# A change to a kernel

A Trainium2 kernel in raw Bass. Each change is traced through the code before it is run; then its result is given, and at the end why.

## The inputs

From the reference program:

~~~python
D_MODEL = 1024
BATCH = 1
SEQ = 1024
DEPTH = 1
CTX_LEN = 256
GRID_W = 64
CHUNK = 64
NORM_EPS = 1e-6
GDN_HEADS = 4
GDN_DK = 128
GDN_DV = 128
GDN_QKV = 3 * GDN_HEADS * GDN_DK
GLA_HEADS = 4
GLA_DK = 64
GLA_DV = 128
GLA_RANK = 16
GLA_NORMALIZER = 16.0
D_FF = 2816
SPLITS = (GDN_HEADS * GDN_DK, GDN_HEADS * GDN_DK, GDN_HEADS * GDN_DV, GDN_HEADS * GDN_DV,
          2 * GDN_HEADS, 2 * GDN_HEADS,
          GLA_HEADS * GLA_DK, GLA_HEADS * GLA_DK, GLA_HEADS * GLA_DV, GLA_HEADS * GLA_DV, 2 * GLA_RANK)
D_IN_PROJ = sum(SPLITS)
MIX_WIDTH = GDN_HEADS * GDN_DV + GLA_HEADS * GLA_DV
kernel_name = "hybrid_gdn_gla_prefix_dit"
_drawn_inputs = setup_inputs
def setup_inputs(seed: int = 0) -> dict:
    key = jax.random.key(seed)
    ks = jax.random.split(key, 24)
    n = jax.random.normal
    d = D_MODEL
    dt = jnp.exp(jax.random.uniform(ks[9], (DEPTH, 2, GDN_HEADS), minval=math.log(1e-3), maxval=math.log(0.1)))
    return {
        "x": n(ks[0], (BATCH, SEQ, d), jnp.float32),
        "c": n(ks[1], (BATCH, d), jnp.float32),
        "ctx": n(ks[2], (BATCH, CTX_LEN, d), jnp.float32),
        "c_ctx": n(ks[3], (d,), jnp.float32),
        "w_mod": n(ks[4], (DEPTH, d, 6 * d), jnp.float32) * d ** -0.5,
        "b_mod": n(ks[5], (DEPTH, 6 * d), jnp.float32) * 0.01,
        "norm1": 1.0 + 0.02 * n(ks[6], (DEPTH, d), jnp.float32),
        "w_in": n(ks[7], (DEPTH, d, D_IN_PROJ), jnp.float32) * d ** -0.5,
        "gdn_conv": n(ks[8], (DEPTH, 3, GDN_QKV), jnp.float32) * 3 ** -0.5,
        "gdn_a_log": jnp.log(jax.random.uniform(ks[10], (DEPTH, 2, GDN_HEADS), minval=1.0, maxval=16.0)),
        "gdn_dt_bias": dt + jnp.log(-jnp.expm1(-dt)),
        "gdn_norm": 1.0 + 0.02 * n(ks[11], (DEPTH, GDN_DV), jnp.float32),
        "gla_w_gk": n(ks[12], (DEPTH, 2, GLA_RANK, GLA_HEADS * GLA_DK), jnp.float32) * GLA_RANK ** -0.5,
        "gla_b_gk": 0.1 * n(ks[13], (DEPTH, 2, GLA_HEADS * GLA_DK), jnp.float32),
        "gla_norm": 1.0 + 0.02 * n(ks[14], (DEPTH, GLA_DV), jnp.float32),
        "w_out": n(ks[15], (DEPTH, MIX_WIDTH, d), jnp.float32) * MIX_WIDTH ** -0.5,
        "norm2": 1.0 + 0.02 * n(ks[16], (DEPTH, d), jnp.float32),
        "w_up": n(ks[17], (DEPTH, d, 2 * D_FF), jnp.float32) * d ** -0.5,
        "ffn_conv": n(ks[18], (DEPTH, 3, 3, 2 * D_FF), jnp.float32) / 3.0,
        "ffn_conv_b": 0.01 * n(ks[19], (DEPTH, 2 * D_FF), jnp.float32),
        "w_down": n(ks[20], (DEPTH, D_FF, d), jnp.float32) * D_FF ** -0.5,
        "final_norm": 1.0 + 0.02 * n(ks[21], (d,), jnp.float32),
    }
def setup_inputs(seed=0):
    import zlib
    import numpy as np
    out = dict(_drawn_inputs(seed))
    spreads = {}
    factors = {'b_mod': 3.04,
     'norm1': 3.637,
     'gdn_norm': 22.363,
     'gla_b_gk': 2.762,
     'gla_norm': 25.128,
     'norm2': 14.099,
     'ffn_conv_b': 31.667,
     'final_norm': 7.215}
    for name, (base, spread) in spreads.items():
        noise = np.random.default_rng([zlib.crc32(name.encode()), seed]).standard_normal(out[name].shape)
        drawn = base * np.exp(spread * noise) if base else spread * noise
        out[name] = __import__('jax').numpy.asarray(drawn.astype(out[name].dtype))
    for name, factor in factors.items():
        out[name] = (out[name] * factor).astype(out[name].dtype)
    return out
~~~

## The kernel

This version passes the check below. Parts that the changes do not touch are left out, as marked.

~~~python
from contextlib import ExitStack
import concourse.bass as bass
from concourse import mybir
F32 = mybir.dt.float32
F32R = mybir.dt.float32r
U8 = mybir.dt.uint8
BF16 = mybir.dt.bfloat16
ACT = mybir.ActivationFunctionType
ALU = mybir.AluOpType
AX_X = mybir.AxisListType.X
P = 128
D = 1024
KT = D // P
LAT = 1024
CTX = 256
TOK = LAT + CTX
NL = LAT // P
NC = CTX // P
NT = NL + NC
# ... lines 20 to 24 left out
FT = FF // P
EPS = 1e-6
# ... lines 27 to 62 left out
def program(nc, x, c, ctx, c_ctx, w_mod, b_mod, norm1, w_in, gdn_conv, gdn_a_log, gdn_dt_bias, gdn_norm,
# ... lines 64 to 66 left out
    def place(name, shape, kb, dt=F32):
        return nc.alloc_sbuf_tensor_at(name, shape, dt, offset=BASE + int(kb * 1024))
    es = ExitStack()
    with es:
        sems = []
        def sem(name):
            sems.append(nc.alloc_semaphore(name))
            return sems[-1]
# ... lines 75 to 78 left out
        PS = es.enter_context(nc.psum_tensor("PS", [P, 8, 512], F32))
# ... lines 80 to 99 left out
        epsc = small("epsc", [P, 1])
# ... lines 101 to 118 left out
        rstd = place("rstd", [P, NT], 189.75)
# ... lines 120 to 204 left out
        with nc.Block() as block:
# ... lines 206 to 270 left out
            def _(g):
# ... lines 272 to 288 left out
                for lvl in range(LEVELS):
                    m = 1 << lvl
                    for side in range(2):
                        v = mtmp[:, side * LEVELS + lvl, :].rearrange("p (b h x) -> p b h x", h=2, x=m)[:, :, side, :]
                        lo = m if side == 0 else 0
                        src = ones[:, 0:64].rearrange("p (b x) -> p b x", x=m)
# ... lines 295 to 321 left out
            def _(pe):
# ... lines 323 to 373 left out
                def sums(kind, h):
# ... lines 375 to 442 left out
            def _(a):
# ... lines 444 to 459 left out
                def h_tile(t):
                    u, row = t % 2, t // NL
                    a.wait_ge(s_xt, t + 1)
                    for k in range(4):
                        ev = a.activation(hT[:, k, t * P:(t + 1) * P], PS[:, 4 + 2 * u, k * P:(k + 1) * P], ACT.Identity,
                                          scale=gain[:, row * KT + k:row * KT + k + 1], bias=mods[:, k, row:row + 1])
# ... lines 466 to 506 left out
                def root(kind, h):
                    a.wait_ge(s_css[kind], h + 1)
                    if kind:
                        a.wait_ge(s_qu, h + 1)
                    b = BANK[kind]
                    ev = a.activation(crn[:, 0:LAT], PS[:, b:b + 2, :].rearrange("p a n -> p (a n)"), ACT.Sqrt, bias=epsc[:, :])
                    if kind:
                        ev = a.activation(crn[:, CTX_AT:CO], PS[:, b + 2, 0:CTX], ACT.Sqrt, bias=epsc[:, :])
                        ev.then_inc(s_bank[kind], 1)
                    else:
                        ev.then_inc(s_bank[kind], 1)
# ... lines 518 to 533 left out
            def _(v):
# ... lines 535 to 562 left out
                def h_tile(t):
                    u, row = t % 2, t // NL
# ... lines 565 to 632 left out
                def part(i):
                    g_, kh = divmod(i, 2)
                    v.wait_ge(s_m2[i % 2], 16 * (i // 2) + 16)
                    for k in range(4):
                        kk = 4 * kh + k
                        if kk:
                            v.wait_ge(s_ma, 4 * i + k)
                            v.scalar_tensor_tensor(out=macc[:, g_, :], in0=wm2[i % 2][:, k, :], scalar=scol[:, kk, 0:1], in1=macc[:, g_, :],
                                                   op0=ALU.mult, op1=ALU.add).then_inc(s_ma, 1)
                        else:
                            v.tensor_scalar(macc[:, g_, :], wm2[i % 2][:, k, :], scol[:, kk, 0:1], None, ALU.mult).then_inc(s_ma, 1)
# ... lines 644 to 729 left out
        STEPS_S = 2 + 2 * (BLK - 1)
# ... lines 731 to 784 left out
        with nc.Block() as block:
            @block.sync
            def _(sp):
# ... lines 788 to 798 left out
                def store(m):
                    c, u = ORDER[m], m % 2
                    for d in range(2):
                        sp.wait_ge(s_w[d], m + 1)
                        sp.dma_start(tile_of(w_img, slab(m, d)), heads(Wm[u][d][:, :])).then_inc(s_ws[u], 16)
                    if m >= NC:
                        for d in range(2):
                            sp.wait_ge(s_a[d], m - NC + 1)
                            sp.dma_start(a_dram[c, d], Am[u][d][:, :]).then_inc(s_as[u], 16)
# ... lines 808 to 1108 left out
            def _(a):
# ... lines 1110 to 1204 left out
                def decayed(t, d):
# ... lines 1206 to 1209 left out
                    for h in range(H):
                        kd = a.activation(hs(Kd[d], h), PS[:, 4 * d + 2, h * P:(h + 1) * P], ACT.Identity,
                                          scale=gexp[:, 1, d, m * H + h:m * H + h + 1])
# ... lines 1213 to 1321 left out
            def _(v):
# ... lines 1323 to 1354 left out
                def solve(b, between):
# ... lines 1356 to 1363 left out
                    done = STEPS_S * b + 2
# ... lines 1365 to 1525 left out
        def cols(d, i, lat):
# ... lines 1527 to 1531 left out
        x1_dram = nc.dram_tensor("x1_spill", (LAT, D), F32, kind="Internal").ap()
# ... lines 1533 to 1564 left out
        mrow_dram = nc.dram_tensor("modulation_row", (4 * D,), F32, kind="Internal").ap()
# ... lines 1566 to 1573 left out
        s_5va, s_5vv = sem("h2_by_act"), sem("h2_by_dve")
        s_hh, s_hlp, s_hlv = sem("h2_high"), sem("h2_low_by_pool"), sem("h2_low_by_dve")
        s_6w = [[sem(f"w_up_in{k}{i}") for i in range(2)] for k in range(2)]
        s_6m, s_6c, s_6t, s_6v = two("up_product"), two("up_centre_tap"), two("up_tap_step"), two("up_taps_done")
# ... lines 1578 to 1610 stand in the diff
            return ap.rearrange("p (r c) -> p r c", c=GRID)
        def target(k, f):
            return acc[f % 2][:, :] if k == 0 else act[f][:, :]
        def tap_col(j, k, f):
# ... lines 1615 to 1619 left out
        def borders(gp, d, m, nb):
            v = halves(gp, m)
            e = v[:, :, :, 0, m - 1] if d == 0 else v[:, :, :, 1, 0]
            return e.unsqueeze(3).to_broadcast([P, 2, nb, m])
        with nc.Block() as block:
            @block.sync
            def _(sp):
# ... lines 1627 to 1665 left out
                for t in range(2, NL + 2):
                    if t + 1 < NL:
                        og_row(t + 1)
                    if t == 2:
                        sp.wait_ge(s_md, 1)
                        sp.dma_start(mrow_dram.rearrange("(j n) -> j n", n=512), mrow8[:, :]).then_inc(s_mrs, 16)
                        sp.wait_ge(s_mrs, 16)
                        sp.dma_start(gbc[:, :], mrow_dram[0:D].rearrange("(o n) -> o n", o=1).to_broadcast([P, D])).then_inc(s_gbc, 16)
# ... lines 1674 to 1677 left out
                    sp.dma_start(x1_dram[TORD[t - 2] * P:(TORD[t - 2] + 1) * P, :], xr[t % 2][:, :]).then_inc(s_x1s[t % 2], 16)
# ... lines 1679 to 1684 left out
                        w_pair(1)
                for f in range(2, FT):
                    for k in range(2):
# ... lines 1688 to 1721 stand in the diff
                g.sem_inc(s_lp, 1)
                def k_args(i):
                    for d in range(2):
                        c, at_ = cols(d, i, True)
# ... lines 1726 to 1728 left out
                        g.tensor_tensor(Ek[d][:, :, :], gP[:, d, :, at(last, 1)].to_broadcast([P, 2, P]),
                                        gP[:, d, :, at(at_, P)], ALU.subtract).then_inc(s_da[d], 1)
                def decayed(i):
                    for d in range(2):
                        c, at_ = cols(d, i, True)
# ... lines 1734 to 1764 left out
                def low(f):
                    for k in range(2):
                        g.wait_ge(s_wh[k], f + 1)
                        g.tensor_tensor(wlo[k][f % 2][:, :, :], wu[k][f % 2][:, :, :], whi[k][f % 2][:, :, :],
                                        ALU.subtract).then_inc(s_wl[k], 1)
                def add(t):
                    g.wait_ge(s_xr[t % 2], 16 * (t // 2) + 16)
                    g.wait_ge(s_5x, t + 1)
                    g.tensor_tensor(xr[t % 2][:, :], xr[t % 2][:, :], gy[:, :], ALU.add).then_inc(s_5a, 1)
                def h2_low(t):
                    g.wait_ge(s_hh, t + 1)
                    g.tensor_tensor(h2lo[:, TORD[t], :, :], h2T[:, TORD[t], :, :], h2hi[:, TORD[t], :, :], ALU.subtract).then_inc(s_hlp, 1)
                for t in range(NL):
                    add(t)
# ... lines 1779 to 1783 left out
                def gated(f):
                    g.wait_ge(s_6s, f + 1)
                    g.wait_ge(s_6v[1], f + 1)
                    g.tensor_tensor(act[f][:, :], act[f][:, :], acc[f % 2][:, :], ALU.mult).then_inc(s_6g, 1)
                for f in range(FT - 1):
# ... lines 1789 to 1800 stand in the diff
                    if k0 == 0:
                        if half == 0:
                            pe.wait_ge(s_w4[n % 2], 16 * (n // 2) + 16)
                        if n == 0:
                            pe.wait_ge(s_hr[2 * half], 16)
                        if n or half:
                            pe.wait_ge(s_c4, 2 * n + half)
                    if n == 0 and half == 0 and k0 == 3:
                        pe.wait_ge(s_hr[1], 16)
                    for k in range(k0, k1):
                        mm = pe.matmul(PS[:, 3, :], ws4[n % 2][:, k, :], hL[half][:, k, :],
# ... lines 1812 to 1847 left out
                def body(i, t):
# ... lines 1849 to 1862 left out
                    for d in range(2):
                        pe.wait_ge(s_qe2[d], i + 1)
                        pe.wait_ge(s_s2[d], t + 1)
                        for p in range(2):
                            mm = pe.matmul(PS[:, 4 + d, 2 * p * P:2 * (p + 1) * P], Qe[d][:, p, :],
                                           Sbd[d][:, p, :, :].rearrange("p a n -> p (a n)"), start=(p == 0), stop=(d == 1),
                                           skip_group_check=True)
# ... lines 1870 to 1890 left out
                def project(t, half):
# ... lines 1892 to 1896 left out
                    cols = slice(half * 512, (half + 1) * 512)
# ... lines 1898 to 1939 left out
                def up(f, k, halves_of):
                    u = f % 2
                    b = 4 * u + 2 * k
                    for kk in range(KT):
                        for half in halves_of:
                            pe.matmul(PS[:, b + half, :], whi[k][u][:, kk, :], h2hi[:, 4 * half:4 * half + 4, kk, :], start=(kk == 0), stop=False)
                        for half in halves_of:
                            pe.matmul(PS[:, b + half, :], whi[k][u][:, kk, :], h2lo[:, 4 * half:4 * half + 4, kk, :], start=False, stop=False)
                        for half in halves_of:
                            mm = pe.matmul(PS[:, b + half, :], wlo[k][u][:, kk, :], h2hi[:, 4 * half:4 * half + 4, kk, :],
# ... lines 1950 to 1963 left out
                for f in range(1, FT):
                    for k in range(2):
                        pe.wait_ge(s_wl[k], f + 1)
# ... lines 1967 to 2012 stand in the diff
                def q_factor(d, i):
                    c, at_ = cols(d, i, True)
                    if i:
                        a.wait_ge(s_s2[d], i + NC + 1)
                    a.activation(Eq[d][:, :, :], gP[:, d, :, at(at_, P)], ACT.Exp, scale=1.0 / 16).then_inc(s_de[d], 1)
                def gate_copy(n, half):
                    a.wait_ge(s_m4, 2 * n + half + 1)
                    a.activation(sz[:, 4 * half:4 * half + 4, n, :], PS[:, 3, :].rearrange("p (t x) -> p t x", x=P), ACT.Copy).then_inc(s_c4, 1)
                def k_factor(d, i):
                    a.wait_ge(s_da[d], i + 1)
                    a.activation(Ek[d][:, :, :], Ek[d][:, :, :], ACT.Exp, scale=1.0 / 16).then_inc(s_dk[d], 1)
                def k_copies(t):
                    a.wait_ge(s_t2[1], t + 1)
                    for d in range(2):
                        a.wait_ge(s_t2[d], t + 1)
                        a.activation(Kdt[d][:, :, :].rearrange("p a n -> p (a n)"), PS[:, 2, 2 * d * P:2 * (d + 1) * P], ACT.Copy).then_inc(s_kd2[d], 1)
# ... lines 2029 to 2059 left out
                def centre(k, f):
# ... lines 2061 to 2064 left out
                    a.activation(target(k, f), PS[:, b:b + 2, :].rearrange("p a n -> p (a n)"), ACT.Identity,
                                 scale=tap_col(4, k, f), bias=tap_col(9, k, f)).then_inc(s_6c[k], 1)
# ... lines 2067 to 2088 left out
                def h2_evac(t):
                    a.wait_ge(s_5u, t + 1)
                    a.wait_ge(s_mc, 2)
                    for k in range(4):
                        ev = a.activation(h2T[:, TORD[t], k, :], PS[:, 4, k * P:(k + 1) * P], ACT.Identity,
                                          scale=gain[:, 2 * KT + k:2 * KT + k + 1], bias=mods[:, 3 * KT + k, 0:1])
# ... lines 2095 to 2099 left out
                def second(t):
                    a.wait_ge(s_5a, t + 1)
                    junk = og2[:, 3:5, :].rearrange("p h n -> p (h n)") if t < 5 else osq[:, :, :].rearrange("p h n -> p (h n)")
                    a.activation(junk, xr[t % 2][:, :], ACT.Square,
                                 accum_out=ss2[:, :]).then_inc(s_5z, 1)
                    a.wait_ge(s_5z, t + 1)
                    a.activation(rt2[:, :], ss2[:, :], ACT.Sqrt, scale=1.0 / D, bias=epsc[:, :]).then_inc(s_5rt, 1)
# ... lines 2107 to 2122 left out
                for t in range(NL):
# ... lines 2124 to 2129 left out
                    if t >= 1:
                        second(t - 1)
# ... lines 2132 to 2136 left out
                        high(0)
                h2_evac(NL - 2)
                h2_high(NL - 2)
                second(NL - 1)
# ... lines 2141 to 2161 stand in the diff
                    if f + 2 < FT:
                        high(f + 2)
# ... lines 2164 to 2183 stand in the diff
                    v.wait_ge(s_5q, t + 1)
                    v.tensor_reduce(oss[:, :], (osq if t else osq0)[:, :, :], AX_X, ALU.add).then_inc(s_5s, 1)
                def scaled(t):
                    v.wait_ge(s_5r, t + 1)
                    v.reciprocal(ors[:, :], ort[:, :]).then_inc(s_5i, 1)
# ... lines 2189 to 2191 left out
                    for g_, o in enumerate((ogb[t % 2][:, :], og2[:, TORD[t], :])):
                        y = v.tensor_tensor(ysb[:, g_ * H:(g_ + 1) * H, :], heads(o), bc(ors[:, g_ * H:(g_ + 1) * H], P), ALU.mult)
                    y.then_inc(s_5y, 1)
                def q_args(l, at_):
# ... lines 2196 to 2199 left out
                    v.tensor_tensor(e[:, :, :, 1, :], halves(gf, m)[:, :, :, 1, :], borders(gf, 0, m, nb), ALU.subtract)
                    v.tensor_tensor(e[:, :, :, 0, :], halves(gb, m)[:, :, :, 0, :], borders(gb, 1, m, nb),
                                    ALU.subtract).then_inc(s_lq, 1)
# ... lines 2203 to 2313 left out
                def second(t):
                    v.wait_ge(s_5rt, t + 1)
                    v.reciprocal(rs2[:, :], rt2[:, :]).then_inc(s_5ri, 1)
                    v.wait_ge(s_5ri, t + 1)
                    if t:
                        v.wait_ge(s_5u, t)
                    v.tensor_scalar(xn2[:, :], xr[t % 2][:, :], rs2[:, 0:1], None, ALU.mult).then_inc(s_5n, 1)
# ... lines 2321 to 2362 left out
                second(NL - 1)
                h2_evac(NL - 1)
                v.wait_ge(s_hh, NL)
                v.tensor_tensor(h2lo[:, NL - 1, :, :], h2T[:, NL - 1, :, :], h2hi[:, NL - 1, :, :], ALU.subtract).then_inc(s_hlv, 1)
                def taps(k, f):
# ... lines 2368 to 2371 left out
                    for n, j in enumerate(TAPS):
# ... lines 2373 to 2377 left out
                        tp = v.scalar_tensor_tensor(out=t_[:, r0:r1, c0:c1], in0=up[:, r0 + dr:r1 + dr, c0 + dc:c1 + dc],
                                                    scalar=tap_col(j, k, f), in1=t_[:, r0:r1, c0:c1],
                                                    op0=ALU.mult, op1=ALU.add)
                        tp.then_inc(s_6t[k] if n < len(TAPS) - 1 else s_6v[k], 1)
# ... lines 2382 to 2431 stand in the diff
    import numpy as _np
    import concourse.bacc as _bacc
    from concourse import mybir as _mybir
# ... lines 2435 to 2441 left out
    args.append(nc.dram_tensor("out_0_dram", (1, LAT, D), F32, kind="ExternalOutput").ap())
# ... lines 2443 to 2445 left out
~~~

## The check

Each version is built for the chip and then run in the instruction-level simulator with its race detector on. The run must end, and the outputs must be finite and agree with the reference within bounds. A version can fail by a data race, a semaphore race, a deadlock, NaN or inf, wrong values, a read of memory that it has not written, or a refusal by the build. The simulator fills memory that was never written with NaN and refuses most reads of bytes that still belong to an earlier tile.

## Change 1, to the kernel above

~~~diff
--- before.py
+++ after.py
@@ -1578,33 +1578,64 @@
         s_6s, s_6g = sem("up_silu"), sem("gated_product")
         s_wh, s_wl = [sem(f"w_up_high{k}") for k in range(2)], [sem(f"w_up_low{k}") for k in range(2)]
         NB7 = 4
+        NR7 = 3
         HALF = LAT // 2
         TT = HALF // P
-        STEPS7 = 2 * FT
-        TAIL7 = 3
-        HEAD7 = 3
-        RAW_AT, HI_W_AT = (175, 187, 151, 163), (179, 143, 155, 167)
-        HI_A_AT, LO_A_AT = (183, 147, 159, 171), (185, 149, 161, 173)
-        wr = [place(f"wr{i}", [P, D], RAW_AT[i]) for i in range(NB7)]
-        wrlo = [place(f"wrlo{i}", [P, D], RAW_AT[i], F32R) for i in range(NB7)]
-        wrhi = [place(f"wrhi{i}", [P, D], HI_W_AT[i], F32R) for i in range(NB7)]
-        ahi = [place(f"ahi{i}", [P, HALF], HI_A_AT[i], F32R) for i in range(NB7)]
-        alo = [place(f"alo{i}", [P, HALF], LO_A_AT[i], F32R) for i in range(NB7)]
-        x1b = place("x1b", [P, NL, D], 63)
-        gbc2 = place("gbc2", [P, D], 15)
-        fng = place("fng", [P, D], 19)
-        yb = [place(f"yb{i}", [P, D], (23, 27, 199, 203)[i]) for i in range(TT)]
-        fss = place("fss", [P, NL], 207)
-        frt = place("frt", [P, NL], 207.125)
+        KH = FT // 2
+        PRODUCTS7 = ("A11 B11", "S2 T2", "A12 B21", "S3 T3", "S1 T1", "A22 T4", "S4 B22")
+        STEPS7 = len(PRODUCTS7) * KH
+        TAIL7 = 4
+        HEAD7 = 6
+        STEP_AT = (175, 183, 15, 23)
+        raw7 = [place(f"raw7{i}", [P, HALF], STEP_AT[i]) for i in range(NB7)]
+        rlo7 = [place(f"rlo7{i}", [P, HALF], STEP_AT[i], F32R) for i in range(NB7)]
+        rhi7 = [place(f"rhi7{i}", [P, HALF], STEP_AT[i] + 2, F32R) for i in range(NB7)]
+        ahi7 = [place(f"ahi7{i}", [P, HALF], STEP_AT[i] + 4, F32R) for i in range(NB7)]
+        alo7 = [place(f"alo7{i}", [P, HALF], STEP_AT[i] + 6, F32R) for i in range(NB7)]
+        as7 = [place(f"as7{i}", [P, HALF], STEP_AT[i] + 6) for i in range(NB7)]
+        t3 = [place(f"t3{j}", [P, HALF], 63 + 2 * j) for j in range(KH)]
+        r2 = [place(f"r2{i}", [P, HALF], (93, 203, 205)[i]) for i in range(NR7)]
+        xq = place("xq", [P, TT, HALF], 85)
+        gbc2 = place("gbc2", [P, D], 199)
+        y10, y01, y11, y00 = [place(f"y7{n}", [P, TT, HALF], 143 + 8 * i) for i, n in enumerate(("10", "01", "11", "00"))]
+        m7 = place("m7", [P, TT, HALF], 63)
+        fng = place("fng", [P, D], 71)
+        sqj = place("sqj", [P, HALF], 75)
+        fsa = place("fsa", [P, NL], 207)
+        fsb = place("fsb", [P, NL], 207.0625)
+        fea = place("fea", [P, NL], 207.125)
+        frt = place("frt", [P, NL], 207.1875)
         frs = place("frs", [P, NL], 207.25)
-        s_7w = [sem(f"w_down_row_in{i}") for i in range(NB7)]
+        def at7(s):
+            return s // KH, s % KH, s % NB7
+        def raw_loads7(s):
+            return 16 * sum((1, 3, 1, 0, 2, 2, 1)[q // KH] for q in range(s % NB7, s + 1, NB7))
+        def tok_half(f, i):
+            return act[f][:, i * HALF:(i + 1) * HALF]
+        def a_of(s):
+            p, j, u = at7(s)
+            if p == 3:
+                return as7[u][:, :]
+            return tok_half(j + KH if p in (2, 5, 6) else j, 1 if p in (4, 5) else 0)
+        def b_of(s):
+            p, j, u = at7(s)
+            return t3[j][:, :] if p == 3 else raw7[u][:, :]
+        s_7w = [sem(f"w_down_part_in{i}") for i in range(NB7)]
         s_7c, s_7n, s_7x = sem("gate2_spread"), sem("final_gain_in"), sem("x1_again_in")
         s_7h, s_7ah = sem("w_down_high"), sem("act_high")
         s_7lp, s_7lv = sem("down_low_by_pool"), sem("down_low_by_dve")
-        s_7f = sem("down_step_done")
+        s_7t3, s_7t = sem("t3_made"), sem("t2_t1_t4_step")
+        s_7s = sem("s1_s2_s4_s3_step")
+        T1_FROM, T4_FROM = KH, 2 * KH
+        S4_FROM, S3_FROM = 2 * KH, 3 * KH
+        s_7f, s_7p = sem("down_step_done"), sem("down_product_done")
         s_7b = [sem(f"down_token_tile_done{i}") for i in range(TT)]
-        s_7e, s_7a = sem("down_gated"), sem("down_added")
-        s_7s, s_7r, s_7i, s_7o = sem("final_squares"), sem("final_roots"), sem("final_rstd"), sem("final_tile")
+        s_7p1, s_7q = sem("first_product_copied"), sem("down_banks_read")
+        s_7g = sem("y01_y10_y00_y11_step")
+        Y01_DONE, Y10_DONE, Y00_DONE = 2 * TT, 4 * TT, 5 * TT
+        s_7m, s_7e, s_7fg = sem("bank_gated"), sem("y_second_done"), sem("y00_gained")
+        s_7sq, s_7fe = sem("final_squares"), sem("first_means")
+        s_7r, s_7i, s_7o, s_7o2 = sem("final_roots"), sem("final_rstd"), sem("final_by_dve"), sem("final_by_act")
         s_out = sem("out_stored")
         wupv = w_up[0].rearrange("(k p) n -> p k n", p=P)
         def grid(ap):
@@ -1688,34 +1719,74 @@
                         sp.wait_ge(s_6m[k], f - 1)
                         sp.dma_start(wu[k][f % 2][:, :, :],
                                      wupv[:, :, f * P + k * FF:(f + 1) * P + k * FF]).then_inc(s_6w[k][f % 2], 16)
-                def row(i):
-                    f = i % FT
-                    sp.dma_start(wr[i % NB7][:, :], w_down[0][f * P:(f + 1) * P, :]).then_inc(s_7w[i % NB7], 16)
+                wd = w_down[0]
+                def b_block(k, c, j):
+                    return wd[(k * KH + j) * P:(k * KH + j + 1) * P, c * HALF:(c + 1) * HALF]
+                def second(n, src, u):
+                    if n >= NR7:
+                        m, j = n - NR7, (n - NR7) % KH
+                        if m < KH:
+                            sp.wait_ge(s_7t3, j + 1)
+                        elif m < 2 * KH:
+                            sp.wait_ge(s_7t, T1_FROM + j + 1)
+                        else:
+                            sp.wait_ge(s_7t, T4_FROM + 2 * j + 1)
+                    elif n:
+                        sp.wait_ge(s_6g, FT)
+                    sp.dma_start(r2[n % NR7][:, :], src).then_inc(s_7w[u], 16)
+                def step_in(s):
+                    p, j, u = at7(s)
+                    if p == 1:
+                        sp.dma_start(t3[j][:, :], b_block(1, 1, j)).then_inc(s_7w[u], 16)
+                        second(j, b_block(0, 1, j), u)
+                    if p in (4, 5):
+                        second((p - 3) * KH + j, b_block(0, 0, j), u)
+                    if p == 3:
+                        return
+                    if s >= NB7:
+                        sp.wait_ge(s_7f, s - NB7 + 1)
+                    k, c = ((0, 0), (0, 0), (1, 0), None, (0, 1), (1, 0), (1, 1))[p]
+                    sp.dma_start(raw7[u][:, :], b_block(k, c, j)).then_inc(s_7w[u], 16)
+                def x1_quarter(i, c):
+                    sp.dma_start(xq[:, :, :], x1_dram.rearrange("(t p) n -> p t n", p=P)[:, TT * i:TT * (i + 1), c * HALF:(c + 1) * HALF]
+                                 ).then_inc(s_7x, 16)
                 sp.wait_ge(s_6m[1], FT - 1)
-                row(0)
-                row(1)
+                step_in(0)
+                step_in(1)
+                sp.wait_ge(s_6g, FT - 1)
+                sp.dma_start(gbc2[:, :], mrow_dram[3 * D:4 * D].rearrange("(o n) -> o n", o=1).to_broadcast([P, D])).then_inc(s_7c, 16)
                 sp.wait_ge(s_6m[1], FT)
-                row(2)
-                row(3)
-                sp.dma_start(gbc2[:, :], mrow_dram[3 * D:4 * D].rearrange("(o n) -> o n", o=1).to_broadcast([P, D])).then_inc(s_7c, 16)
+                step_in(2)
+                step_in(3)
                 for i in range(2):
                     sp.wait_ge(s_x1s[i], 8 * NL)
-                sp.dma_start(x1b[:, :, :], x1_dram.rearrange("(t p) n -> p t n", p=P)).then_inc(s_7x, 16)
-                sp.dma_start(fng[:, :], final_norm.rearrange("(o n) -> o n", o=1).to_broadcast([P, D])).then_inc(s_7n, 16)
-                def store(t):
-                    sp.wait_ge(s_7o, t + 1)
-                    sp.dma_start(out[0][t * P:(t + 1) * P, :], x1b[:, t, :]).then_inc(s_out, 16)
-                for i in range(NB7, STEPS7):
-                    if i - NB7 == FT - 1:
-                        sp.wait_ge(s_7b[TT - 1], 1)
-                    else:
-                        sp.wait_ge(s_7f, i - NB7 + (1 if i - NB7 < FT else 0))
-                    row(i)
-                    if i >= FT + 10 and i < FT + 10 + TT:
-                        store(i - FT - 10)
+                x1_quarter(0, 1)
+                for s in range(NB7, STEPS7):
+                    if s == 4 * KH:
+                        sp.wait_ge(s_7g, Y01_DONE)
+                        x1_quarter(1, 0)
+                    if s == 5 * KH + 3:
+                        sp.wait_ge(s_7g, Y10_DONE)
+                        x1_quarter(0, 0)
+                    if s == 6 * KH + 4:
+                        sp.wait_ge(s_7t, T4_FROM + 2 * KH)
+                        sp.dma_start(fng[:, :], final_norm.rearrange("(o n) -> o n", o=1).to_broadcast([P, D])).then_inc(s_7n, 16)
+                        sp.wait_ge(s_7g, Y00_DONE)
+                        x1_quarter(1, 1)
+                    step_in(s)
+                def store(t, c, y):
+                    sp.dma_start(out[0][t * P:(t + 1) * P, c * HALF:(c + 1) * HALF], y[:, t % TT, :]).then_inc(s_out, 16)
                 for t in range(TT, NL):
-                    store(t)
-                sp.wait_ge(s_out, 16 * NL)
+                    sp.wait_ge(s_7o, 2 * (t - TT) + 1)
+                    store(t, 0, y10)
+                    sp.wait_ge(s_7o, 2 * (t - TT) + 2)
+                    store(t, 1, y11)
+                for t in range(TT):
+                    sp.wait_ge(s_7o2, t + 1)
+                    store(t, 0, y00)
+                    sp.wait_ge(s_7o, 2 * TT + t + 1)
+                    store(t, 1, y01)
+                sp.wait_ge(s_out, 32 * NL)
             @block.gpsimd
             def _(g):
                 g.sem_inc(s_lK, 1)
@@ -1789,12 +1860,74 @@
                     if f + 2 < FT:
                         low(f + 2)
                     gated(f)
-                for i in range(HEAD7):
-                    g.wait_ge(s_7h, i + 1)
-                    g.tensor_tensor(wrlo[i][:, :], wr[i][:, :], wrhi[i][:, :], ALU.subtract)
-                    g.wait_ge(s_7ah, i + 1)
-                    g.tensor_tensor(alo[i][:, :], act[i][:, 0:HALF], ahi[i][:, :], ALU.subtract).then_inc(s_7lp, 1)
+                def low7(s):
+                    u = s % NB7
+                    g.wait_ge(s_7h, s + 1)
+                    g.tensor_tensor(rlo7[u][:, :], raw7[u][:, :], rhi7[u][:, :], ALU.subtract)
+                    g.wait_ge(s_7ah, s + 1)
+                    g.tensor_tensor(alo7[u][:, :], a_of(s), ahi7[u][:, :], ALU.subtract).then_inc(s_7lp, 1)
+                def sums_of_a(j):
+                    g.wait_ge(s_6g, KH + j + 1)
+                    g.tensor_tensor(tok_half(j, 1), tok_half(j, 1), tok_half(KH + j, 1), ALU.add).then_inc(s_7s, 1)
+                    g.wait_ge(s_7s, 2 * j + 1)
+                    if j < HEAD7:
+                        g.wait_ge(s_7lp, j + 1)
+                    else:
+                        g.wait_ge(s_7lv, j - HEAD7 + 1)
+                    g.tensor_tensor(tok_half(j, 0), tok_half(j, 1), tok_half(j, 0), ALU.subtract).then_inc(s_7s, 1)
+                def s4_of(j):
+                    g.wait_ge(s_7lv, 2 * KH + j - HEAD7 + 1)
+                    g.wait_ge(s_7s, 2 * j + 2)
+                    g.tensor_tensor(tok_half(KH + j, 0), tok_half(KH + j, 0), tok_half(j, 0), ALU.subtract).then_inc(s_7s, 1)
+                def s3_of(j):
+                    s = 3 * KH + j
+                    g.wait_ge(s_7f, s - NB7 + 1)
+                    g.tensor_tensor(as7[s % NB7][:, :], tok_half(KH + j, 1), tok_half(j, 0), ALU.subtract).then_inc(s_7s, 1)
+                def t1_of(j):
+                    s = 4 * KH + j
+                    g.wait_ge(s_7w[s % NB7], raw_loads7(s))
+                    g.tensor_tensor(raw7[s % NB7][:, :], raw7[s % NB7][:, :], r2[(KH + j) % NR7][:, :], ALU.subtract).then_inc(s_7t, 1)
+                def t4_of(j):
+                    s = 5 * KH + j
+                    g.wait_ge(s_7w[s % NB7], raw_loads7(s))
+                    g.tensor_tensor(raw7[s % NB7][:, :], raw7[s % NB7][:, :], r2[(2 * KH + j) % NR7][:, :], ALU.subtract).then_inc(s_7t, 1)
+                    g.wait_ge(s_7t, T4_FROM + 2 * j + 1)
+                    g.tensor_tensor(raw7[s % NB7][:, :], raw7[s % NB7][:, :], t3[j][:, :], ALU.subtract).then_inc(s_7t, 1)
+                def gate_and_add(y, c, t, ready, n, done):
+                    if t == 0:
+                        g.wait_ge(s_7c, 16)
+                        g.wait_ge(s_7q, ready)
+                        g.wait_ge(s_7x, 16 * n)
+                    g.tensor_tensor(y[:, t, :], y[:, t, :], gbc2[:, c * HALF:(c + 1) * HALF], ALU.mult).then_inc(s_7g, 1)
+                    g.wait_ge(s_7g, done + 2 * t + 1)
+                    g.tensor_tensor(y[:, t, :], y[:, t, :], xq[:, t, :], ALU.add).then_inc(s_7g, 1)
+                for s in range(HEAD7):
+                    low7(s)
                 gated(FT - 1)
+                for j in range(KH):
+                    sums_of_a(j)
+                for j in range(KH):
+                    s4_of(j)
+                for j in range(KH):
+                    s3_of(j)
+                    if 3 <= j < 3 + TT:
+                        gate_and_add(y01, 1, j - 3, 1, 1, 0)
+                for j in range(KH):
+                    t1_of(j)
+                    if 6 <= j < 6 + TT:
+                        gate_and_add(y10, 0, j - 6, 3, 2, Y01_DONE)
+                for j in range(KH):
+                    t4_of(j)
+                g.wait_ge(s_7q, 2)
+                g.wait_ge(s_7x, 48)
+                for t in range(TT):
+                    g.tensor_tensor(y00[:, t, :], y00[:, t, :], xq[:, t, :], ALU.add).then_inc(s_7g, 1)
+                for t in range(TT):
+                    gate_and_add(y11, 1, t, 4, 4, Y00_DONE)
+                g.wait_ge(s_7n, 16)
+                for t in range(TT):
+                    g.wait_ge(s_7sq, t + 1)
+                    g.tensor_tensor(y00[:, t, :], y00[:, t, :], fng[:, 0:HALF], ALU.mult).then_inc(s_7fg, 1)
             @block.tensor
             def _(pe):
                 def gate_part(n, half, k0, k1):
@@ -1967,46 +2100,41 @@
                         if f >= 2:
                             pe.wait_ge(s_6v[k], f - 1)
                         up(f, k, (0, 1)).then_inc(s_6m[k], 1)
-                def ready(i):
-                    if i < HEAD7:
-                        pe.wait_ge(s_7lp, i + 1)
+                def ready(s):
+                    if s < HEAD7:
+                        pe.wait_ge(s_7lp, s + 1)
                     else:
-                        pe.wait_ge(s_7lv, i - HEAD7 + 1)
-                def part(i, t):
-                    f, u = i % FT, i % NB7
+                        pe.wait_ge(s_7lv, s - HEAD7 + 1)
+                def part(s, t):
+                    p, j, u = at7(s)
+                    b = 4 * (p % 2) + t
+                    fresh = p in (0, 1, 4) and j == 0
                     tok = slice(t * P, (t + 1) * P)
-                    if i == FT:
-                        pe.wait_ge(s_7e, t + 1)
-                    halves_of = (slice(0, 512), slice(512, 1024))
-                    for half, cols in enumerate(halves_of):
-                        pe.matmul(PS[:, 2 * t + half, :], ahi[u][:, tok], wrhi[u][:, cols], start=(f == 0), stop=False)
-                    for half, cols in enumerate(halves_of):
-                        pe.matmul(PS[:, 2 * t + half, :], ahi[u][:, tok], wrlo[u][:, cols], start=False, stop=False)
-                    for half, cols in enumerate(halves_of):
-                        mm = pe.matmul(PS[:, 2 * t + half, :], alo[u][:, tok], wrhi[u][:, cols], start=False, stop=(f == FT - 1))
-                    return mm
-                for i in range(HEAD7):
-                    ready(i)
-                    for t in range(3):
-                        if i == 0:
-                            pe.wait_ge(s_6v[t % 2], FT - 1 + (t == 2))
-                        part(i, t)
-                pe.wait_ge(s_6v[1], FT)
-                for i in range(HEAD7):
-                    part(i, 3).then_inc(s_7f, 1)
-                for i in range(HEAD7, STEPS7 - TAIL7):
-                    ready(i)
+                    pe.matmul(PS[:, b, :], ahi7[u][:, tok], rhi7[u][:, :], start=fresh, stop=False, skip_group_check=True)
+                    pe.matmul(PS[:, b, :], ahi7[u][:, tok], rlo7[u][:, :], start=False, stop=False, skip_group_check=True)
+                    return pe.matmul(PS[:, b, :], alo7[u][:, tok], rhi7[u][:, :], start=False, stop=(j == KH - 1), skip_group_check=True)
+                def banks_free(p, t):
+                    if p < 2:
+                        pe.wait_ge(s_6v[t // 2], FT - 1 + p)
+                    elif p == 2:
+                        pe.wait_ge(s_7p1, 1)
+                    else:
+                        pe.wait_ge(s_7q, p - 2)
+                for s in range(STEPS7 - TAIL7):
+                    p, j, u = at7(s)
+                    ready(s)
                     for t in range(TT):
-                        mm = part(i, t)
-                        if i == FT - 1:
-                            mm.then_inc(s_7b[t], 1)
-                    if i != FT - 1:
-                        mm.then_inc(s_7f, 1)
-                for i in range(STEPS7 - TAIL7, STEPS7):
-                    ready(i)
+                        if j == 0:
+                            banks_free(p, t)
+                        mm = part(s, t)
+                    mm.then_inc(s_7f, 1)
+                    if j == KH - 1:
+                        pe.sem_inc(s_7p, 1)
+                for s in range(STEPS7 - TAIL7, STEPS7):
+                    ready(s)
                 for t in range(TT):
-                    for i in range(STEPS7 - TAIL7, STEPS7):
-                        mm = part(i, t)
+                    for s in range(STEPS7 - TAIL7, STEPS7):
+                        mm = part(s, t)
                     mm.then_inc(s_7b[t], 1)
             @block.scalar
             def _(a):
@@ -2141,21 +2269,39 @@
                 h2_evac(NL - 1)
                 h2_high(NL - 1)
                 high(1)
-                def high7(i):
-                    f, u, p = i % FT, i % NB7, i // FT
-                    a.wait_ge(s_7w[u], 16 * (i // NB7) + 16)
-                    a.activation(wrhi[u][:, :], wr[u][:, :], ACT.Copy).then_inc(s_7h, 1)
-                    a.wait_ge(s_6g, f + 1)
-                    a.activation(ahi[u][:, :], act[f][:, p * HALF:(p + 1) * HALF], ACT.Copy).then_inc(s_7ah, 1)
+                def high7(s):
+                    p, j, u = at7(s)
+                    if p in (0, 2, 6):
+                        a.wait_ge(s_7w[u], raw_loads7(s))
+                    elif p == 1:
+                        a.wait_ge(s_7t, j + 1)
+                    elif p == 3:
+                        a.wait_ge(s_7f, s - NB7 + 1)
+                    elif p == 4:
+                        a.wait_ge(s_7t, T1_FROM + j + 1)
+                    else:
+                        a.wait_ge(s_7t, T4_FROM + 2 * j + 2)
+                    a.activation(rhi7[u][:, :], b_of(s), ACT.Copy).then_inc(s_7h, 1)
+                    if p == 0:
+                        a.wait_ge(s_6g, j + 1)
+                    elif p == 1:
+                        a.wait_ge(s_7s, 2 * j + 2)
+                    elif p == 2 and j == 0:
+                        a.wait_ge(s_6g, FT)
+                    elif p == 3:
+                        a.wait_ge(s_7s, S3_FROM + j + 1)
+                    elif p == 6:
+                        a.wait_ge(s_7s, S4_FROM + j + 1)
+                    a.activation(ahi7[u][:, :], a_of(s), ACT.Copy).then_inc(s_7ah, 1)
                 def silu(f):
                     a.wait_ge(s_6v[0], f + 1)
                     a.activation(acc[f % 2][:, :], acc[f % 2][:, :], ACT.Silu).then_inc(s_6s, 1)
-                def square(t):
-                    a.wait_ge(s_7a, t + 1)
-                    a.activation(yb[t % TT][:, :], x1b[:, t, :], ACT.Square, accum_out=fss[:, t:t + 1]).then_inc(s_7s, 1)
-                def root(t, n):
-                    a.wait_ge(s_7s, t + n)
-                    a.activation(frt[:, t:t + n], fss[:, t:t + n], ACT.Sqrt, scale=1.0 / D, bias=epsc[:, :]).then_inc(s_7r, 1)
+                def square(t, y, sums):
+                    a.activation(sqj[:, :], y[:, t % TT, :], ACT.Square, accum_out=sums[:, t:t + 1]).then_inc(s_7sq, 1)
+                def root(t):
+                    a.wait_ge(s_7fe, 1 + (t < TT))
+                    a.wait_ge(s_7sq, NL + (t - TT + 1 if t >= TT else TT + t + 1))
+                    a.activation(frt[:, t:t + 1], fsb[:, t:t + 1], ACT.Sqrt, scale=1.0 / D, bias=fea[:, t:t + 1]).then_inc(s_7r, 1)
                 for f in range(FT - 1):
                     centre(0, f)
                     centre(1, f)
@@ -2164,20 +2310,38 @@
                     silu(f)
                 centre(0, FT - 1)
                 high7(0)
+                high7(1)
                 centre(1, FT - 1)
-                high7(1)
                 high7(2)
                 silu(FT - 1)
-                for i in range(HEAD7, FT + 4):
-                    high7(i)
+                for s in range(3, STEPS7):
+                    high7(s)
+                    if s == KH + 3:
+                        a.wait_ge(s_7p, 1)
+                        a.activation(y10[:, :, :], PS[:, 0:TT, :], ACT.Copy).then_inc(s_7p1, 1)
+                    if s == 6 * KH + 5:
+                        a.wait_ge(s_7t, T4_FROM + 2 * KH)
+                        for t in range(TT):
+                            a.wait_ge(s_7g, Y10_DONE + t + 1)
+                            square(t, y00, fsa)
+                for t in range(TT, NL):
+                    a.wait_ge(s_7g, Y00_DONE + 2 * (t - TT) + 2)
+                    square(t, y11, fsa)
+                a.wait_ge(s_7e, 1)
+                for t in range(TT, NL):
+                    square(t, y10, fsb)
+                    root(t)
+                def scaled_y00(t):
+                    a.wait_ge(s_7i, TT + t + 1)
+                    a.wait_ge(s_7fg, t + 1)
+                    a.activation(y00[:, t, :], y00[:, t, :], ACT.Copy, scale=frs[:, t:t + 1]).then_inc(s_7o2, 1)
                 for t in range(TT):
-                    square(t)
-                root(0, TT)
-                for i in range(FT + 4, STEPS7):
-                    high7(i)
-                for t in range(TT, NL):
-                    square(t)
-                    root(t, 1)
+                    a.wait_ge(s_7e, 2 + t)
+                    square(t, y01, fsb)
+                    root(t)
+                    if t:
+                        scaled_y00(t - 1)
+                scaled_y00(TT - 1)
             @block.vector
             def _(v):
                 def reduced(t):
@@ -2382,50 +2546,83 @@
                 for f in range(FT):
                     for k in range(2):
                         taps(k, f)
-                def low7(i):
-                    f, u, p = i % FT, i % NB7, i // FT
-                    v.wait_ge(s_7h, i + 1)
-                    v.tensor_tensor(wrlo[u][:, :], wr[u][:, :], wrhi[u][:, :], ALU.subtract)
-                    v.wait_ge(s_7ah, i + 1)
-                    v.tensor_tensor(alo[u][:, :], act[f][:, p * HALF:(p + 1) * HALF], ahi[u][:, :],
-                                    ALU.subtract).then_inc(s_7lv, 1)
-                def gate7(t):
-                    u = t % TT
-                    v.wait_ge(s_7b[u], t // TT + 1)
-                    v.tensor_tensor(yb[u][:, :], PS[:, 2 * u:2 * u + 2, :].rearrange("p a n -> p (a n)"), gbc2[:, :],
-                                    ALU.mult).then_inc(s_7e, 1)
-                def add7(t):
-                    v.wait_ge(s_7e, t + 1)
-                    v.tensor_tensor(x1b[:, t, :], x1b[:, t, :], yb[t % TT][:, :], ALU.add).then_inc(s_7a, 1)
-                def finish(t, n, r):
+                def low7(s):
+                    u = s % NB7
+                    v.wait_ge(s_7h, s + 1)
+                    v.tensor_tensor(rlo7[u][:, :], b_of(s), rhi7[u][:, :], ALU.subtract)
+                    v.wait_ge(s_7ah, s + 1)
+                    v.tensor_tensor(alo7[u][:, :], a_of(s), ahi7[u][:, :], ALU.subtract).then_inc(s_7lv, 1)
+                def t3_and_t2(j):
+                    s = KH + j
+                    v.wait_ge(s_7w[s % NB7], raw_loads7(s))
+                    v.tensor_tensor(t3[j][:, :], t3[j][:, :], r2[j % NR7][:, :], ALU.subtract).then_inc(s_7t3, 1)
+                    v.wait_ge(s_7t3, j + 1)
+                    v.tensor_tensor(raw7[s % NB7][:, :], raw7[s % NB7][:, :], t3[j][:, :], ALU.add).then_inc(s_7t, 1)
+                def gate_row(c):
+                    return gbc2[:, c * HALF:(c + 1) * HALF].unsqueeze(1).to_broadcast([P, TT, HALF])
+                for s in range(HEAD7, KH):
+                    low7(s)
+                t3_and_t2(0)
+                for j in range(KH):
+                    if j + 1 < KH:
+                        t3_and_t2(j + 1)
+                    low7(KH + j)
+                for s in range(2 * KH, STEPS7):
+                    low7(s)
+                    if s == 2 * KH + 3:
+                        v.wait_ge(s_7p, 2)
+                        v.wait_ge(s_7p1, 1)
+                        v.tensor_tensor(y01[:, :, :], PS[:, TT:2 * TT, :], y10[:, :, :], ALU.add).then_inc(s_7q, 1)
+                    if s == 3 * KH + 3:
+                        v.wait_ge(s_7p, 3)
+                        v.wait_ge(s_7c, 16)
+                        v.tensor_tensor(y00[:, :, :], PS[:, 0:TT, :], gate_row(0), ALU.mult).then_inc(s_7q, 1)
+                    if s == 4 * KH + 3:
+                        v.wait_ge(s_7p, 4)
+                        v.tensor_tensor(y11[:, :, :], PS[:, TT:2 * TT, :], y10[:, :, :], ALU.add).then_inc(s_7q, 1)
+                    if s == 5 * KH + 3:
+                        v.wait_ge(s_7p, 5)
+                        v.wait_ge(s_7q, 3)
+                        v.tensor_tensor(y11[:, :, :], PS[:, 0:TT, :], y11[:, :, :], ALU.add).then_inc(s_7q, 1)
+                    if s == 6 * KH + 5:
+                        v.wait_ge(s_7p, 6)
+                        v.wait_ge(s_7t, T4_FROM + 2 * KH)
+                        v.tensor_tensor(m7[:, :, :], PS[:, TT:2 * TT, :], gate_row(0), ALU.mult).then_inc(s_7m, 1)
+                        v.wait_ge(s_7m, 1)
+                        v.wait_ge(s_7g, Y10_DONE)
+                        v.tensor_tensor(y10[:, :, :], y10[:, :, :], m7[:, :, :], ALU.add).then_inc(s_7e, 1)
+                def first_means(i):
+                    tt = slice(i * TT, (i + 1) * TT)
+                    v.wait_ge(s_7sq, TT * (i + 1))
+                    v.tensor_scalar(fea[:, tt], fsa[:, tt], 1.0 / D, EPS, ALU.mult, ALU.add).then_inc(s_7fe, 1)
+                def rstd(t, r):
                     v.wait_ge(s_7r, r)
-                    v.reciprocal(frs[:, t:t + n], frt[:, t:t + n]).then_inc(s_7i, 1)
+                    v.reciprocal(frs[:, t:t + 1], frt[:, t:t + 1]).then_inc(s_7i, 1)
                     v.wait_ge(s_7i, r)
-                    for j in range(t, t + n):
-                        v.scalar_tensor_tensor(out=x1b[:, j, :], in0=x1b[:, j, :], scalar=frs[:, j:j + 1], in1=fng[:, :],
-                                               op0=ALU.mult, op1=ALU.mult).then_inc(s_7o, 1)
-                for i in range(HEAD7, FT + 3):
-                    low7(i)
-                v.wait_ge(s_7c, 16)
-                v.wait_ge(s_6g, FT)
+                def finish(t, c, y):
+                    v.scalar_tensor_tensor(out=y[:, t % TT, :], in0=y[:, t % TT, :], scalar=frs[:, t:t + 1],
+                                           in1=fng[:, c * HALF:(c + 1) * HALF], op0=ALU.mult, op1=ALU.mult).then_inc(s_7o, 1)
+                def second_half(t):
+                    v.wait_ge(s_7b[t], 1)
+                    v.tensor_tensor(m7[:, t, :], PS[:, t, :], gbc2[:, HALF:D], ALU.mult).then_inc(s_7m, 1)
+                    v.wait_ge(s_7m, 2 + t)
+                    if t == 0:
+                        v.wait_ge(s_7g, Y01_DONE)
+                    v.tensor_tensor(y01[:, t, :], y01[:, t, :], m7[:, t, :], ALU.add).then_inc(s_7e, 1)
+                first_means(1)
+                first_means(0)
+                v.wait_ge(s_7n, 16)
+                for t in range(TT, NL):
+                    rstd(t, t - TT + 1)
+                    finish(t, 0, y10)
+                    finish(t, 1, y11)
                 for t in range(TT):
-                    gate7(t)
-                v.wait_ge(s_7x, 16)
-                for t in range(TT):
-                    add7(t)
-                low7(FT + 3)
-                low7(FT + 4)
-                v.wait_ge(s_7n, 16)
-                finish(0, TT, 1)
-                for i in range(FT + 5, STEPS7):
-                    low7(i)
-                gate7(TT)
-                add7(TT)
-                for t in range(TT + 1, NL):
-                    gate7(t)
-                    add7(t)
-                    finish(t - 1, 1, t - TT + 1)
-                finish(NL - 1, 1, TT + 1)
+                    second_half(t)
+                    if t:
+                        rstd(t - 1, TT + t)
+                        finish(t - 1, 1, y01)
+                rstd(TT - 1, 2 * TT)
+                finish(TT - 1, 1, y01)
 _INS = ["x", "c", "ctx", "c_ctx", "w_mod", "b_mod", "norm1", "w_in", "gdn_conv", "gdn_a_log", "gdn_dt_bias", "gdn_norm",
         "gla_w_gk", "gla_b_gk", "gla_norm", "w_out", "norm2", "w_up", "ffn_conv", "ffn_conv_b", "w_down", "final_norm"]
 def kernel(**inputs):
~~~

### Trace

1. Hunks in order.
- Declarations: the second phase becomes seven half-size products (Winograd form), KH = 11 if FT = 22, so STEPS7 = 77. New buffers are raw7/rlo7/rhi7/ahi7/alo7/as7 at 175, 183, 15, 23 KiB; t3 at 63 to 85; xq at 85 to 93; r2 at 93, 203, 205; gbc2 at 199; y at 143 to 175; m7 at 63; fng at 71; sqj at 75; small sums at 207. New semaphores s_7*.
- Sync: step_in, second, x1_quarter, stores.
- Pool: low7, sums_of_a, s4, s3, t1, t4, gate_and_add, y00 gain.
- PE: part on bank 4*(p%2)+t, banks_free, s_7p.
- Act: high7, y10 copy, squares, roots, y00 scaling.
- DVE: low7, t3_and_t2, bank reads, finish.

2. Algebra. S1 = A21+A22, S2 = S1-A11, S4 = A12-S2, S3 = A11-A21 normally. tok_half(j,1) is token half 1, f<11, so A21; tok_half(KH+j,1) is A22. sums_of_a writes S1 over A21 and S2 over A11; s4_of writes A12-S2 over A12. s3_of takes A22 - S2 = A22-S1+A11 = A11-A21. T3 = B22-B12: b_block(1,1)-b_block(0,1). T2 = B11+T3. T1 = B12-B11 from raw (0,1) minus r2 (0,0). T4 = B21-B11-T3 = B21-T2. These are consistent.

3. Products: P1 = A11B11, P2' = S2T2, P3 = A12B21, S3T3, S1T1, A22T4, S4B22. PE: p0 in low banks, p1 in high, p2 adds to low, p3 adds to high, p4 fresh low, p5 adds to high, p6 adds to low. y10 copies P1. y01 = high(P2')+P1 = U1. y00 = P1+P3. y11 = high(P2'+S3T3)+P1 = U2. Then y11 += S1T1, giving C22 = U2+S1T1. C21 = U2 + A22(B21-T2) = high after p5 + P1, which matches y10 + gated high. C12 = U1 + S1T1 + S4B22, which is y01 + low after p6. All agree.

4. PE accumulation. p=3 adds onto banks 4 to 7 after p=1 and no start; the bits stay set, so it accumulates. p=4 j=0 starts fresh in banks 0 to 3, after y00 was read (s_7q 2). banks_free(3): s_7q>=1 (y01 read high). p=5: s_7q>=3, y11 read of high. p=6: s_7q>=4, y11 read of low. p=2: s_7p1, y10 copy of low. The y01 read of high waits s_7p>=2. With TAIL7=4 the tail steps 73..76 are all p=6, and s_7p reaches 6 after p5. Does `pe.sem_inc(s_7p, 1)` mean completion? The Trainium skill (PSUM page) says an increment on a trailing nop is not a completion signal, because the sequencer only waits for dispatch. Here the increment stands alone after the last matmul, which carries s_7f. The readers wait on s_7p only.

5. Does another wait cover s_7p? For p=0, the reader is Act at s=14, after high7(14). high7(14), p=1, waits s_7t>=4; DVE's t3_and_t2(3) waits s_7w[14%4=2] at raw_loads7(14), whose load in step_in(14) waits s_7f>=11. The last matmul of p=0 is step 10, whose s_7f is the 11th. So the chain gives s_7f>=11 before the copy: completion is ordered by data. Is this deliberate for the rest? y01 read at s=25, after low7(25): high7(25), p=2, waits raw_loads7(25), load after s_7f>=22. Step 21 is the 22nd. Closed. y00 at s=36, p=3: high7 waits s_7f>=33 and step 32 is the 33rd. y11 at s=47: load after s_7f>=44. s=58: s_7f>=55. s=71: s_7f>=68, p5 ends at step 65, 66. Each placement at offset 3 supplies completion, so the bare increment decides nothing.

6. Semaphore s_7w counts. raw_loads7 counts per slot for q congruent to s. Counts: p0 1, p1 3, p2 1, p3 0, p4 2, p5 2, p6 1. For slot u a wait of the full total: can a later load on that slot raise it early? step_in(s+4) waits s_7f>=s+1 for its raw7, but for p=1 the t3 and second loads are issued before that wait, and p=4,5 issue second before it. Take s=7 (p0, slot 3) waiting for 16; step_in(11), p=1, slot 11%4=3, issues t3[0] and r2 before waiting s_7f>=8. Step_in(11) comes after step_in(10), which waited s_7f>=7. So step 7's own load, issued in step_in(7), may still be in flight while t3[0] increments the same semaphore. Is raw7 for step 7 landed? Step_in(7) was issued after s_7f>=4; step_in(10) needed s_7f>=7, meaning steps 0..6 done. Step 7's load is not implied. Then s_7w[3] at 32 (slot 3: steps 3, 7) can be met with increments from the step 7 load or from t3[0] and r2 of step 11.

7. Is something else proving it? Sync between step_in(7) and step_in(11) waits only s_7f>=5,6,7, none depending on step 7. Both DMAs are from one queue, and the DMA page of the Trainium skill says completion is not FIFO, and that two DMAs in flight on one semaphore can satisfy a wait before the first landed. high7(7) waits 16*2=32. `sp.dma_start(t3[0]...)` has only s_7f>=7 ahead. So high7(7) may read raw7[3] while the load is in flight. For s=8, step_in(12) issues t3[1] and second(1) after s_7f>=8; second(1) waits `s_6g, FT`. Same gap: t3[1] can land ahead of step 8's load.

8. Within one step: p=1 has three loads all awaited by total, which is safe unless step s+4's early loads join. Step 15 loads t3[4] and then second waits s_7t3>=2 while slot 3's step 11 loads may be pending; again t3[4] is issued after s_7f>=11 only, while the wait of step 11 wants 80. Step 11 itself is not implied.

9. Space. STEP_AT 175+8=183, 183+8=191, 15..31; `rstd` at 189.75 is dead by then. gbc2 199..203, r2 203..207. gbc2 loads after s_6g>=FT-1 and r2[1], r2[2] after s_6g>=FT. r2[0] at 93 and t3 at 63..85 carry no wait of their own; their former tenants are in left-out lines, though the old x1b occupied 63..95 then, after s_6m[1] at FT and s_x1s. xq at 85 lies in that range too.

10. Pool overwrites. sums_of_a(j) overwrites A21 then A11 after s_7lp/s_7lv for low7(j), whose s_7ah wait covers Act's read. s4_of waits low7 of 22+j, index 2*KH+j-6+1. s3_of reads tok_half(j,0) after S2. as7 shares bytes with alo7, freed by s_7f. t1_of(0), s=44, runs on raw7[0] after the load. r2 reuse waits s_7t3, T1 and T4 counts; s_7t at T4_FROM+2j+1 is the first T4 subtraction. gate_and_add waits hold: Y01_DONE=8, Y10_DONE=16, Y00_DONE=20. fng at 71 and m7 at 63 wait s_7t>=44, after all t3 reads by Pool; DVE's t3 reads of p=3 precede.

11. Deadlock look. Sync at s=44 waits s_7g>=8, produced in Pool's s3_of loop at j=3..6, needing s_7q 1 (s=25) and s_7x 16. At s=58, s_7g>=16: t1 j=6..9 needs s=53 load, issued earlier. s=70 waits s_7t 44, needing loads up to s=65, issued. All reachable.

12. Weighing. The algebra, bank order and ring order close. The riskiest place is the shared s_7w[u]: high7(7) waiting for 32 can be met by increments of step 11's t3 load rather than step 7's own. The checker sees a wait that different increments can meet, on a condition present on every schedule since the issue is not ordered after the wait. The forecast is a semaphore race, ahead of any data race it implies.

Verdict before the run: it fails with a semaphore race (chance of passing: 30 in 100).

### Result

The version failed with a semaphore race.

~~~text
SemaphoreRace: SP (I-5883) increments semaphore 212:w_down_part_in3 from 32 to 48 and is not ordered after Activation (I-12246)'s wait for it >= 32, which can be met by SP (I-5876) (incremented it to 32) and also by this update: on hardware the wait may pass after either.
~~~

## Trying a fix

Steps 6 to 8 found it: SP's I-5883, 32 to 48 on `w_down_part_in3`, is step 11's t3[0] load; I-5876 is step 7's load, counted by Activation I-12246. Every p 1, 4 or 5 early load must follow `step_in`'s `s_7f` wait.

~~~diff
--- before.py
+++ after.py
@@ -1737,4 +1737,8 @@
                 def step_in(s):
                     p, j, u = at7(s)
+                    if p == 3:
+                        return
+                    if s >= NB7:
+                        sp.wait_ge(s_7f, s - NB7 + 1)
                     if p == 1:
                         sp.dma_start(t3[j][:, :], b_block(1, 1, j)).then_inc(s_7w[u], 16)
@@ -1742,8 +1746,4 @@
                     if p in (4, 5):
                         second((p - 3) * KH + j, b_block(0, 0, j), u)
-                    if p == 3:
-                        return
-                    if s >= NB7:
-                        sp.wait_ge(s_7f, s - NB7 + 1)
                     k, c = ((0, 0), (0, 0), (1, 0), None, (0, 1), (1, 0), (1, 1))[p]
                     sp.dma_start(raw7[u][:, :], b_block(k, c, j)).then_inc(s_7w[u], 16)
~~~

At step 11, `s_7f` at 8 means step 7's matmuls are done, hence its wait for 32 has passed; the same holds at 80 and in the later products. Counts and addresses stay. No new cycle is expected, because each consumer already needs the raw load behind the same wait. The remaining risk is a fault hidden so far: a former tenant in left-out lines, the bare `s_7p` increments, or numerical error. Chance of passing: 77 in 100.

The patched version failed with a data race.

~~~text
RaceCondition: Single-core race (core 0)
WRITE(sqj_5672) without proper synchronization with prior op WRITE(sqj_5672) which is Activation instruction #887, but this WRITE is only synchronized with Activation instructions through #878.
Prior Instruction I-12477 : ACT Activation wait:S[y01_y10_y00_y11_step]>=17 out=[dt.float32@sqj_5672_set:[[512, 128], [1, 512]], dt.float32@fsa_5673_set:[[8, 128], [1, 1]]] in=[dt.float32@y700_5669_set:[[2048, 128], [1, 512]], 0, 1, 0] func=ActivationFunctionType.Square  update:S[final_squares]++1
Current Instruction I-12479 : ACT Activation wait:S[y01_y10_y00_y11_step]>=18 out=[dt.float32@sqj_5672_set:[[512, 128], [1, 512]], dt.float32@fsa_5673_set+1:[[8, 128], [1, 1]]] in=[dt.float32@y700_5669_set+512:[[2048, 128], [1, 512]], 0, 1, 0] func=ActivationFunctionType.Square  update:S[final_squares]++1
~~~

### A second try, on top of the first

The semaphore race is gone, and a fault that it hid now shows. Activation's first two y00 squares, I-12477 and I-12479, both write `sqj`. I-12479 waits only for the Pool's step 18, and is synchronized through Activation instruction #878, short of #887, which is I-12477. The change set this off by giving all sixteen squares one scratch row. A repair can make each square wait for the previous one's `s_7sq` increment. The y00 squares need counts 1 to 3, the y11 squares 4 to 7, and the first y10 square 8. The same slip stands at each of these places except the first y11 square. Later y10 and y01 squares follow a `root`, which already waits for the preceding square's count, 9 to 15. Waits where the squares are issued therefore suffice, with no more space.

~~~diff
--- before.py
+++ after.py
@@ -2324,9 +2324,13 @@
                         for t in range(TT):
                             a.wait_ge(s_7g, Y10_DONE + t + 1)
+                            if t:
+                                a.wait_ge(s_7sq, t)
                             square(t, y00, fsa)
                 for t in range(TT, NL):
                     a.wait_ge(s_7g, Y00_DONE + 2 * (t - TT) + 2)
+                    a.wait_ge(s_7sq, t)
                     square(t, y11, fsa)
                 a.wait_ge(s_7e, 1)
+                a.wait_ge(s_7sq, NL)
                 for t in range(TT, NL):
                     square(t, y10, fsb)
~~~

Every rewrite of `sqj` now follows the completion of the square before it. The counts are Activation's own earlier increments, so no cycle arises. Readers of `s_7sq` keep their counts. The rest of the tail holds when recounted. What remains is an unseen hazard in the tail, or values outside the bounds. Chance of passing: 84 in 100.

The patched version passed the check.

The pass confirms both repairs together, though the patched version was not run on a chip. Both faults are cured, but the first move also adds order. "Every p 1, 4 or 5 early load must follow" is too wide: only the t3 loads of steps 11 to 14 and the r2 loads of steps 11 to 13 lacked order. `second`'s own waits cover the rest, except the r2 loads of steps 44 to 46, which `sp.wait_ge(s_7g, Y01_DONE)` covers; all of these lose their early issue. The second move orders writes of a row that no printed line reads, so in the printed code that overlap could not have changed an output.

## Why change 1 failed

A load may increment a slot's semaphore only once the previous consumer has passed its wait, or after the increments which that wait counts. The first message reports a load for which neither holds. The Trainium skill's DMA page adds that two in-flight DMAs sharing a semaphore can fill a count before the earlier one has landed, so a chip could read stale raw7 bytes.

Before the change each step issued one load on its slot's semaphore, behind the wait that released the slot. From step 15 on, other waits give the same order. For steps 44 to 46 it is the wait for `Y01_DONE`, since Pool reaches that count only after `s3_of(6)` has waited for `s_7f` at 36. For the others it is the waits inside `second`: before t3[4] is issued, `second(3)` has waited for `t3_and_t2(0)`, which comes after the wait of step 11.

The second run gives another rule: the check wants two writes of one scratch row by Activation ordered by a wait on a completed increment or by an explicit drain. Program order on that engine is not enough for it, even though no printed line reads `sqj`. Before the change the squares of tiles 0 to 3 wrote four separate `yb` rows.

The trace in hindsight. Step 7 decided the first failure, with the right cause. Step 6 says "s=7 (p0, slot 3) waiting for 16"; the value is 32, as step 7 then states. Step 10 says "sums_of_a(j) overwrites A21 then A11 after s_7lp/s_7lv"; the A21 write comes before that wait, behind only `s_6g`, and product 0 reads only A11 there.

The second overlap that step 7 names, t3[1] against the wait of step 8, is not run separately; the patched version removes it too. Step 8 is false where it says that t3[4] is issued after `s_7f >= 11` only: in `step_in(14)`, `second(3)` has already waited `s_7t3 >= 1`. Step 5 closes with "Each placement at offset 3", but the last placement, s = 71, is at offset 5; its conclusion does not depend on this. Step 9's "is dead by then" rested on left-out lines.

The trace places `sqj` at 75 in step 1 but never asks what orders one square's write after another's. That gap hid behind the semaphore race until the second run, so "The riskiest place" in step 12 was not the only fault.

To carry over. When loads are added to a ring slot's existing semaphore, check that each is issued behind a wait proving that the slot's previous consumer has passed its own wait, or that the increments which that wait counts have all arrived. A release wait printed below the new load does not cover it. When scratch rows are merged into one, check that each write is ordered after the one before it by a wait or an explicit drain, between two Activation writes too.
